# Re-timing the per-head attention pipeline across PE, ScalarE and VectorE: deferred probability transposes, earlier evacuation and q/k norm, three-bank forget-bias build

A Trainium2 kernel in raw Bass, reviewed for correctness before it was run.

## The reference

~~~python
import math
import jax, jax.numpy as jnp
from jax import lax
import numpy as np
D_MODEL = 2048
BATCH = 1
SEQ = 256
DEPTH = 1
CHUNK = 64
Q_BLOCK = 128
FOX_HEADS = 8
FOX_HEAD_DIM = 128
DIFF_HEADS = 8
DIFF_QK_DIM = 64
DIFF_HEAD_DIM = 2 * DIFF_QK_DIM
ROPE_DIM = DIFF_QK_DIM // 4
ROPE_THETA = 500000.0
D_FF = 5504
CONV_WIDTH = 3
EPS = 1e-6
NEG_INF = -1e30
FOX_W = FOX_HEADS * FOX_HEAD_DIM
DIFF_W = DIFF_HEADS * DIFF_HEAD_DIM
MIX_W = FOX_W + DIFF_W
IN_COLS = 3 * FOX_W + FOX_HEADS + 3 * DIFF_W
kernel_name = "hybrid_fox_diffattn_convffn"
def rms_norm(x, g):
    xf = x.astype(jnp.float32)
    y = xf * lax.rsqrt(jnp.mean(xf * xf, axis=-1, keepdims=True) + EPS)
    return (y * g.astype(jnp.float32)).astype(x.dtype)
def partial_rope(x, cos, sin):
    half = ROPE_DIM // 2
    xr, xp = x[..., :ROPE_DIM], x[..., ROPE_DIM:]
    x1, x2 = xr[..., :half], xr[..., half:]
    c = cos[None, :, None, None, :].astype(x.dtype)
    s = sin[None, :, None, None, :].astype(x.dtype)
    rot = jnp.concatenate([x1 * c - x2 * s, x2 * c + x1 * s], axis=-1)
    return jnp.concatenate([rot, xp], axis=-1)
def mixer_layer(x, norm1_g, w_in, b_forget, fox_q_g, fox_k_g, diff_q_g, diff_k_g,
                lam_q1, lam_k1, lam_q2, lam_k2, diff_subln_g, w_out, layer_idx):
    B, S, _ = x.shape
    nb = S // Q_BLOCK
    lambda_init = 0.8 - 0.6 * math.exp(-0.3 * layer_idx)
    h = rms_norm(x, norm1_g)
    proj = h @ w_in
    cuts = [FOX_W, 2 * FOX_W, 3 * FOX_W, 3 * FOX_W + FOX_HEADS,
            3 * FOX_W + FOX_HEADS + DIFF_W, 3 * FOX_W + FOX_HEADS + 2 * DIFF_W]
    fq, fk, fv, flog, dq, dk, dv = jnp.split(proj, cuts, axis=-1)
    pos = jnp.arange(S, dtype=jnp.int32)
    fq = rms_norm(fq.reshape(B, S, FOX_HEADS, FOX_HEAD_DIM), fox_q_g)
    fk = rms_norm(fk.reshape(B, S, FOX_HEADS, FOX_HEAD_DIM), fox_k_g)
    fv = fv.reshape(B, S, FOX_HEADS, FOX_HEAD_DIM)
    log_f = jax.nn.log_sigmoid(flog.astype(jnp.float32) + b_forget.astype(jnp.float32))
    c = jnp.cumsum(log_f, axis=1)
    fq_blk = fq.reshape(B, nb, Q_BLOCK, FOX_HEADS, FOX_HEAD_DIM).transpose(1, 0, 3, 2, 4)
    cq_blk = c.reshape(B, nb, Q_BLOCK, FOX_HEADS).transpose(1, 0, 3, 2)
    fk_h = fk.transpose(0, 2, 1, 3)
    fv_h = fv.transpose(0, 2, 1, 3)
    ck = c.transpose(0, 2, 1)
    inv_freq = ROPE_THETA ** (-jnp.arange(0, ROPE_DIM, 2, dtype=jnp.float32) / ROPE_DIM)
    ang = pos.astype(jnp.float32)[:, None] * inv_freq[None, :]
    cos, sin = jnp.cos(ang), jnp.sin(ang)
    dq = partial_rope(rms_norm(dq.reshape(B, S, DIFF_HEADS, 2, DIFF_QK_DIM), diff_q_g), cos, sin)
    dk = partial_rope(rms_norm(dk.reshape(B, S, DIFF_HEADS, 2, DIFF_QK_DIM), diff_k_g), cos, sin)
    dv_h = dv.reshape(B, S, DIFF_HEADS, DIFF_HEAD_DIM).transpose(0, 2, 1, 3)
    dq_blk = dq.reshape(B, nb, Q_BLOCK, DIFF_HEADS, 2, DIFF_QK_DIM).transpose(1, 0, 3, 4, 2, 5)
    dk_h = dk.transpose(0, 2, 3, 1, 4)
    lam = (jnp.exp(jnp.sum(lam_q1.astype(jnp.float32) * lam_k1.astype(jnp.float32)))
           - jnp.exp(jnp.sum(lam_q2.astype(jnp.float32) * lam_k2.astype(jnp.float32)))
           + lambda_init)
    qpos_blk = pos.reshape(nb, Q_BLOCK)
    fox_scale = FOX_HEAD_DIM ** -0.5
    diff_scale = DIFF_QK_DIM ** -0.5
    def attend_block(args):
        fq_b, cq_b, dq_b, qpos = args
        s_f = jnp.einsum('bhqd,bhkd->bhqk', fq_b, fk_h).astype(jnp.float32) * fox_scale
        s_f = s_f + cq_b[..., :, None] - ck[..., None, :]
        frame_mask = pos[None, :] <= qpos[:, None]
        p_f = jax.nn.softmax(jnp.where(frame_mask, s_f, NEG_INF), axis=-1)
        o_f = jnp.einsum('bhqk,bhkd->bhqd', p_f.astype(fv_h.dtype), fv_h)
        s_d = jnp.einsum('bhcqd,bhckd->bhcqk', dq_b, dk_h).astype(jnp.float32) * diff_scale
        chunk_mask = (pos[None, :] // CHUNK) <= (qpos[:, None] // CHUNK)
        p_d = jax.nn.softmax(jnp.where(chunk_mask, s_d, NEG_INF), axis=-1)
        a_d = p_d[:, :, 0] - lam * p_d[:, :, 1]
        o_d = jnp.einsum('bhqk,bhkd->bhqd', a_d.astype(dv_h.dtype), dv_h)
        o_d = rms_norm(o_d, diff_subln_g) * (1.0 - lambda_init)
        return o_f, o_d
    o_f, o_d = lax.map(attend_block, (fq_blk, cq_blk, dq_blk, qpos_blk))
    o_f = o_f.transpose(1, 0, 3, 2, 4).reshape(B, S, FOX_W)
    o_d = o_d.transpose(1, 0, 3, 2, 4).reshape(B, S, DIFF_W)
    mixed = jnp.concatenate([o_f, o_d], axis=-1)
    return x + mixed @ w_out
def conv_ffn(x, norm2_g, w_up, conv_w, conv_b, w_down):
    h = rms_norm(x, norm2_g)
    u = h @ w_up
    u = lax.conv_general_dilated(
        u, conv_w[:, None, :].astype(u.dtype), window_strides=(1,),
        padding=[(CONV_WIDTH - 1, 0)], dimension_numbers=('NWC', 'WIO', 'NWC'),
        feature_group_count=2 * D_FF) + conv_b
    gate, val = jnp.split(u, 2, axis=-1)
    return x + (jax.nn.silu(gate) * val) @ w_down
def setup_inputs(seed: int = 0) -> dict:
    key = jax.random.key(seed)
    ks = jax.random.split(key, 20)
    f32 = jnp.float32
    nrm = lambda k, shape, s: jax.random.normal(k, shape, f32) * s
    gain = lambda k, shape: 1.0 + 0.02 * jax.random.normal(k, shape, f32)
    return {
        "x": jax.random.normal(ks[0], (BATCH, SEQ, D_MODEL), f32),
        "norm1_g": gain(ks[1], (DEPTH, D_MODEL)),
        "w_in": nrm(ks[2], (DEPTH, D_MODEL, IN_COLS), D_MODEL ** -0.5),
        "b_forget": 3.0 + 0.5 * jax.random.normal(ks[3], (DEPTH, FOX_HEADS), f32),
        "fox_q_g": gain(ks[4], (DEPTH, FOX_HEAD_DIM)),
        "fox_k_g": gain(ks[5], (DEPTH, FOX_HEAD_DIM)),
        "diff_q_g": gain(ks[6], (DEPTH, DIFF_QK_DIM)),
        "diff_k_g": gain(ks[7], (DEPTH, DIFF_QK_DIM)),
        "lam_q1": nrm(ks[8], (DEPTH, DIFF_QK_DIM), 0.1),
        "lam_k1": nrm(ks[9], (DEPTH, DIFF_QK_DIM), 0.1),
        "lam_q2": nrm(ks[10], (DEPTH, DIFF_QK_DIM), 0.1),
        "lam_k2": nrm(ks[11], (DEPTH, DIFF_QK_DIM), 0.1),
        "diff_subln_g": gain(ks[12], (DEPTH, DIFF_HEAD_DIM)),
        "w_out": nrm(ks[13], (DEPTH, MIX_W, D_MODEL), MIX_W ** -0.5),
        "norm2_g": gain(ks[14], (DEPTH, D_MODEL)),
        "w_up": nrm(ks[15], (DEPTH, D_MODEL, 2 * D_FF), D_MODEL ** -0.5),
        "conv_w": nrm(ks[16], (DEPTH, CONV_WIDTH, 2 * D_FF), CONV_WIDTH ** -0.5),
        "conv_b": nrm(ks[17], (DEPTH, 2 * D_FF), 0.02),
        "w_down": nrm(ks[18], (DEPTH, D_FF, D_MODEL), D_FF ** -0.5),
    }
def reference(x, norm1_g, w_in, b_forget, fox_q_g, fox_k_g, diff_q_g, diff_k_g,
              lam_q1, lam_k1, lam_q2, lam_k2, diff_subln_g, w_out, norm2_g,
              w_up, conv_w, conv_b, w_down):
    for l in range(DEPTH):
        x = mixer_layer(x, norm1_g[l], w_in[l], b_forget[l], fox_q_g[l], fox_k_g[l],
                        diff_q_g[l], diff_k_g[l], lam_q1[l], lam_k1[l], lam_q2[l],
                        lam_k2[l], diff_subln_g[l], w_out[l], l)
        x = conv_ffn(x, norm2_g[l], w_up[l], conv_w[l], conv_b[l], w_down[l])
    return x
_drawn_inputs = setup_inputs
def setup_inputs(seed=0):
    import zlib
    import numpy as np
    out = dict(_drawn_inputs(seed))
    spreads = {}
    factors = {'norm1_g': 2.754,
     'fox_q_g': 8.0,
     'fox_k_g': 8.0,
     'diff_q_g': 4.749,
     'diff_k_g': 5.14,
     'lam_k1': 8.0,
     'lam_q2': 8.0,
     'diff_subln_g': 5.8,
     'norm2_g': 4.179,
     'conv_b': 4.385}
    for name, (base, spread) in spreads.items():
        noise = np.random.default_rng([zlib.crc32(name.encode()), seed]).standard_normal(out[name].shape)
        drawn = base * np.exp(spread * noise) if base else spread * noise
        out[name] = __import__('jax').numpy.asarray(drawn.astype(out[name].dtype))
    for name, factor in factors.items():
        out[name] = (out[name] * factor).astype(out[name].dtype)
    return out
~~~

## The kernel before

This version passed the check below.

Parts that the change does not touch are left out, as marked.

~~~python
from contextlib import ExitStack
import numpy as np
import concourse.bass as bass
from concourse import mybir
F32 = mybir.dt.float32
F32R = mybir.dt.float32r
ALU = mybir.AluOpType
ACT = mybir.ActivationFunctionType
AX_X = mybir.AxisListType.X
P = 128
S, D, F = 256, 2048, 5504
H = 8
HD = 128
HEADS = 2 * H
M = S // P
KT = D // P
FT = F // P
QKV = 3 * HD
CHUNK, ROPE_HALF, DQK = 64, 8, 64
EPS = 1e-6
NEG = -1e30
LAMBDA_INIT = 0.2
RING = 4
PW = 1024
W0 = 2 * (QKV + H)
W1 = 2 * QKV
IN_PIECES = 8 * HEADS
OUT_PIECES, UP_PIECES, DOWN_PIECES = KT * KT // 8, 2 * FT * KT // 8, FT * KT // 8
OUT0 = IN_PIECES
UP0 = OUT0 + OUT_PIECES
DOWN0 = UP0 + UP_PIECES
ALL_PIECES = DOWN0 + DOWN_PIECES
OCTET = 8
SROW = P + S
C_ID, C_TRI, C_FM, C_DM, C_COS, C_SIN, C_END = np.cumsum([0, P, 2 * P, SROW, SROW, 64, 64]).tolist()
R_FG, R_DG, R_BF, R_LAM, R_END = np.cumsum([0, 2 * HD, 2 * HD, M * H, 4 * DQK]).tolist()
V_G1, V_G2, V_SG, V_CW, V_END = np.cumsum([0, KT, KT, 1, 8 * FT]).tolist()
B_T, B_S, B_O = 4, 5, 7
FOX_AT = dict(turn=2, scores=3, probs=5, values=6)
DIFF_AT = dict(turn=3, scores=4, probs=7)
TRAIL_AT = dict(values=0, norm=1)
OUT_AT = dict(turn=1, scores=2, probs=4, values=5)
def hybrid_layer_kernel(nc, xT_d, w0_d, win_d, wrest_d, const_d, sel_d, row_d, vec_d, out_d):
    with ExitStack() as ctx:
        def sb(name, cols, dt=F32, parts=P, stack=ctx):
            return stack.enter_context(nc.sbuf_tensor(name, [parts, cols], dt))
        def sem(name):
            return ctx.enter_context(nc.semaphore(name))
        ps = ctx.enter_context(nc.psum_tensor("ps", [P, 8 * 512], F32))
        raw = sb("raw", RING * PW)
# ... lines 51 to 68 left out
        with ExitStack() as att:
# ... lines 70 to 74 left out
            const = sa("const", C_END)
            sel = sa("sel", H * P, F32, H)
            row = sa("row", R_END)
            ones_sub = sa("ones_sub", P)
# ... lines 79 to 82 left out
            qn = sa("qn", M * 2 * HD)
            ss, ss2, rs, rsg, nt8 = [sa(n, 8) for n in ("ss", "ss2", "rs", "rsg", "nt8")]
            rms_in, r1g, nt1 = [sa(n, M) for n in ("rms_in", "r1g", "nt1")]
            oms = sa("oms", S)
            org = sa("org", S)
            rope = sa("rope", 4 * 64)
            qkT = sa("qkT", 512)
# ... lines 90 to 103 left out
            z = sa("z", 6 * M * H)
            cT = sa("cT", S, F32, H)
            cq = sa("cq", M * H)
            sg = sa("sg", 1)
        a_s = sb("a_s", FT * 2 * S, F32R)
# ... lines 109 to 113 left out
        r1_in, r1_ln, r1_guess, r1_sq, r1_half = [sem("r1_" + n) for n in ("in", "ln", "guess", "sq", "half")]
        rstd_in, rstd_ln, rstd_guess, rstd_sq = [sem("rstd_" + n) for n in ("in", "ln", "guess", "sq")]
        ors_in, ors_ln, ors_guess, ors_sq, ors_half = [sem("ors_" + n) for n in ("in", "ln", "guess", "sq", "half")]
        r2_in, r2_ln, r2_guess, r2_sq, r2_half = [sem("r2_" + n) for n in ("in", "ln", "guess", "sq", "half")]
        xhi_ready, xs_ready = sem("xhi_ready"), sem("xs_ready")
# ... lines 119 to 131 left out
        z_abs, z_ln = sem("z_abs"), sem("z_ln")
        cbc_mm, bias_built, head_bias = sem("cbc_mm"), sem("bias_built"), sem("head_bias")
        xu_done, x1_done, x1hi_done, x1sq_done = sem("xu_done"), sem("x1_done"), sem("x1hi_done"), sem("x1sq_done")
        x1sum_done, h2_ready, rms2_mm, r2_ready = sem("x1sum_done"), sem("h2_ready"), sem("rms2_mm"), sem("r2_ready")
# ... lines 136 to 141 left out
        def f32(ap):
            return ap.bitcast(F32)
        def slot(t, s, n=PW, at=0):
            return t[:, s * PW + at:s * PW + at + n]
        def tile(t, i, n=S, width=S, at=0):
            return t[:, bass.ds(i * width + at, n)]
        ident = const[:, C_ID:C_ID + P]
        block = ctx.enter_context(nc.Block())
# ... lines 150 to 177 left out
        def _(pe):
# ... lines 179 to 192 left out
            def transposes(f, kind):
# ... lines 194 to 197 left out
                last.then_inc(tp_done, 1)
            def scores(f, kind):
                pe.wait_ge(qkT_ready, f)
                for c in range(1 if kind == "fox" else 2):
                    rows = slice(0, P) if kind == "fox" else slice(c * DQK, (c + 1) * DQK)
                    pe.matmul(bank(B_S + c, 0, P), qkT[rows, 0:P], qkT[rows, S:S + P], start=True, stop=True,
                              skip_group_check=True)
                    last = pe.matmul(bank(B_S + c, P, S), qkT[rows, P:S], qkT[rows, S:2 * S], start=True, stop=True,
                                     skip_group_check=True)
                last.then_inc(s_done, 1)
            def prob_transposes(f, kind):
                pe.wait_ge(p_ready, f)
                src = s_sb if kind == "fox" else pd
                for i in range(3):
                    last = pe.transpose(bank(B_T, i * P, P), src[:, i * P:(i + 1) * P], ident)
                last.then_inc(pt_done, 1)
            def values(f, p, first=False):
                pe.wait_ge(pT_ready, f)
                if not first:
                    pe.wait_ge(mixlo_done, f - 1)
                v = [qkv[:, (p * M + m) * QKV + 2 * HD:(p * M + m + 1) * QKV] for m in range(M)]
# ... lines 219 to 225 left out
            def forget_sums():
# ... lines 227 to 229 left out
                tri, tri_ones = const[:, C_TRI:C_TRI + P], const[:, C_TRI:C_TRI + 2 * P]
                rows = ps[0:H, 0:S]
                pe.matmul(rows, nlf[0], tri_ones, start=True, stop=False, skip_group_check=True)
                pe.matmul(rows[:, P:S], nlf[1], tri, start=False, stop=True, skip_group_check=True)
                pe.matmul(bank(0, S, H), tri, nlf[0], start=True, stop=True, skip_group_check=True)
                pe.matmul(bank(0, S + H, H), tri, nlf[1], start=True, stop=False, skip_group_check=True)
                pe.matmul(bank(0, S + H, H), ones_one[:], nlf[0], start=False, stop=True,
                          skip_group_check=True).then_inc(c_mm, 1)
            def forget_rows(h):
                if h == 0:
                    pe.wait_ge(sel_landed, 16)
                    pe.wait_ge(c_copied, 1)
                if h >= 2:
                    pe.wait_ge(bias_built, h - 1)
                pe.matmul(bank(1 - h % 2, 0, S), sel[:, h * P:(h + 1) * P], cT[:], start=True, stop=True,
                          skip_group_check=True).then_inc(cbc_mm, 1)
            def attention_steps(f, p, kind, b, at, first=False):
                if b == at["turn"]:
                    transposes(f, kind)
                if b == at["scores"]:
                    scores(f, kind)
                if b == at["probs"]:
                    prob_transposes(f, kind)
                if b == at.get("values"):
                    values(f, p)
                if first and b == 2:
                    forget_sums()
                if first and 3 <= b <= 6:
                    forget_rows(2 * (b - 3))
                    forget_rows(2 * (b - 3) + 1)
            def trailing_steps(f, p, b, first=False):
                if b == TRAIL_AT["values"]:
                    values(f - 1, p, first)
                if b == TRAIL_AT["norm"]:
                    subln_sums(f - 1)
            def frame(f, par, kind, trail=False, first=False, second=False):
                W = QKV + H if kind is None else QKV
                for b in range(8):
                    pe.wait_ge(split_done, f * 8 + (b + 1))
                    if b == 0 and kind is not None and not first:
                        pe.wait_ge(evac_done, f * 4 - 4)
                    if b == 0 and second:
                        pe.wait_ge(bias_built, H)
                    for k2 in range(2):
                        kt = 2 * b + k2
                        if kind is None:
                            pe.wait_ge(xs_ready, kt + 1)
                        last = mm3_tokens(par, W, kt, b % RING, k2)
                    last.then_inc(piece_used, 1)
                    if trail:
                        trailing_steps(f, par, b, first=second)
                    if kind is not None:
                        attention_steps(f, 1 - par, kind, b, FOX_AT if kind == "fox" else DIFF_AT, first)
            frame(0, 0, None)
            pe.wait_ge(xsum_ready, 1)
# ... lines 285 to 289 left out
            pe.wait_ge(const_landed, 16)
            frame(1, 1, "diff", first=True)
            frame(2, 0, "diff", trail=True, second=True)
            frame(3, 1, "diff", trail=True)
            with pe.Fori(2, H // 2) as i:
                frame(i * 2, 0, "diff", trail=True)
                frame(i * 2 + 1, 1, "diff", trail=True)
            frame(H, 0, "diff", trail=True)
            frame(H + 1, 1, "fox", trail=True)
            with pe.Fori(H // 2 + 1, H) as i:
                frame(i * 2, 0, "fox")
                frame(i * 2 + 1, 1, "fox")
            for b in range(8):
                pe.wait_ge(split_done, OUT0 + b + 1)
                for t in range(8):
                    kt, n = 2 * b + t // 4, t % 4
                    if b == 0 and t == 0:
                        pe.wait_ge(mixlo_done, HEADS - 1)
                        pe.wait_ge(evac_done, 4 * (HEADS - 1))
                    if b == 0 and t == 2:
                        pe.wait_ge(evac_done, 4 * HEADS)
                    if kt == KT - 1 and n == 0:
                        pe.wait_ge(mixlo_done, HEADS)
                    mxt = mixed[:, kt * 2 * S:(kt + 1) * 2 * S]
                    last = mm3_features(n, b % RING, t, mxt, mxt[:, 0:S], kt == 0, kt == KT - 1)
                last.then_inc(piece_used, 1)
                attention_steps(HEADS, 1, "fox", b, OUT_AT)
            def out_pair(i, first):
                for b in range(4):
                    pe.wait_ge(split_done, i * 4 + (OUT0 + 8 + b + 1))
                    if b % 2 == 0 and not first:
                        pe.wait_ge(x1_done, i * 2 + (3 + b // 2))
                    for t in range(8):
# ... lines 323 to 329 left out
            def up_pair(i, first):
                for b in range(4):
                    pe.wait_ge(split_done, i * 4 + (UP0 + b + 1))
                    if b % 2 == 0 and not first:
                        pe.wait_ge(v_sum if b else g_sum, i)
                    for t in range(8):
                        kt = 8 * (b % 2) + t
                        if first and b < 2:
                            pe.wait_ge(h2_ready, kt + 1)
                        hs = xs[:, kt * 2 * S:(kt + 1) * 2 * S]
                        last = mm3_features(6 + b // 2, b, t, hs, hs[:, 0:S], kt == 0, kt == KT - 1)
                    last.then_inc(piece_used, 1)
                    if first and b == 1:
                        pe.wait_ge(x1sum_done, KT)
                        pe.matmul(bank(0, 0, S), ones_mean[:], accx[:, 0:S], start=True, stop=True,
# ... lines 345 to 348 left out
            def down_piece(d, kt, s, edge=None):
# ... lines 350 to 353 left out
                for n in range(OCTET):
                    if edge == "start0" and n == 6:
                        pe.wait_ge(g_sum, FT)
                        pe.wait_ge(v_sum, FT)
# ... lines 358 to 379 left out
        def _(act):
# ... lines 381 to 385 left out
            def x_hi(kt):
                if kt % 4 == 0:
                    act.wait_ge(x_landed[kt // 4], 16)
                act.activation(xs[:, kt * 2 * S:kt * 2 * S + S], xT[:, kt * S:(kt + 1) * S], ACT.Copy,
                               scale=vec[:, V_G1 + kt:V_G1 + kt + 1]).then_inc(xhi_ready, 1)
            def evacuate(f, par, n=QKV):
                act.wait_ge(piece_used, f * 8 + 8)
                for m in range(M):
                    act.activation(sq[:, m * 2 * HD:(m + 1) * 2 * HD], bank(2 * par + m, 0, 2 * HD),
                                   ACT.Square, scale=r1[:, m:m + 1]).then_inc(evac_done, 1)
                for m in range(M):
                    act.activation(qkv[:, (par * M + m) * QKV:(par * M + m + 1) * QKV], bank(2 * par + m, 0, QKV),
                                   ACT.Copy, scale=r1[:, m:m + 1]).then_inc(evac_done, 1)
            def guess_rsqrt(y, x, x_ready, ln_done, guess, count):
                act.wait_ge(x_ready, count)
                act.activation(y, x, ACT.Ln).then_inc(ln_done, 1)
# ... lines 402 to 406 left out
            def exps(f, kind):
                act.wait_ge(negmax_done, f)
                for c in range(1 if kind == "fox" else 2):
                    for qb in range(2):
                        lo, n = c * SROW + qb * P, P * (1 + qb)
                        i = 2 * c + qb
                        last = act.activation(s_sb[:, lo:lo + n], s_sb[:, lo:lo + n], ACT.Exp, bias=nmx[:, i:i + 1],
                                              accum_out=lsum[:, i:i + 1])
                last.then_inc(exp_done, 1)
            def copy_pT(f):
                act.wait_ge(pt_done, f)
                act.activation(pT[:], bank(B_T, 0, SROW), ACT.Copy).then_inc(pT_ready, 1)
            def mix_hi(f, kind):
                act.wait_ge(pv_done if kind == "fox" else onorm_done, f)
                src = bank(B_O, 0, S) if kind == "fox" else on[:]
                act.activation(tile(mixed, f - 1, S, 2 * S), src, ACT.Copy).then_inc(mixhi_done, 1)
            def square_o(f):
                act.wait_ge(pv_done, f)
                act.activation(osq[:], bank(B_O, 0, S), ACT.Square).then_inc(osq_done, 1)
            def attention_steps(f, kind, b, at):
                if b == at["turn"]:
                    copy_qkT(f)
                if b == at["scores"] + 1:
                    exps(f, kind)
                if b == at["probs"]:
                    copy_pT(f)
                if b == at.get("values"):
                    mix_hi(f, kind)
            def trailing_steps(f, b):
                if b == TRAIL_AT["values"]:
                    square_o(f - 1)
                if b == TRAIL_AT["norm"] + 1:
                    guess_rsqrt(org[:], oms[:], ors_in, ors_ln, ors_guess, f - 1)
                    mix_hi(f - 1, "diff")
            def frame(f, par, kind, trail=False, first=False, last=False):
                if kind is not None:
                    n = 4 if kind == "fox" else 8
                    guess_rsqrt(rsg[:, 0:n], ss2[:, 0:n], rstd_in, rstd_ln, rstd_guess, f)
                for b in range(8):
                    if kind is None and b < 4:
                        x_hi(8 + 2 * b)
                        x_hi(9 + 2 * b)
                    w = PW if last and b >= 4 else W0 if kind is None and b < 4 else W1
                    split_hi(f * 8 + (b + 4), b % RING, f * 2 + (2 + b // 4), w)
                    if trail:
                        trailing_steps(f, b)
                    if kind is not None:
                        attention_steps(f, kind, b, FOX_AT if kind == "fox" else DIFF_AT)
                    if first and b == 1:
                        act.wait_ge(z_abs, 1)
                        act.activation(z[:, 3 * M * H:4 * M * H], z[:, 2 * M * H:3 * M * H], ACT.Exp).then_inc(z_exp, 1)
                        act.wait_ge(z_exp, 1)
                        act.activation(z[:, 4 * M * H:5 * M * H], z[:, 3 * M * H:4 * M * H], ACT.Ln,
                                       bias=1.0).then_inc(z_ln, 1)
                if kind is None:
                    act.wait_ge(lam_sums, 2)
                    act.activation(lams[:, 2:4], lams[:, 0:2], ACT.Exp).then_inc(lam_exp, 1)
                    guess_rsqrt(r1g[:], rms_in[:], r1_in, r1_ln, r1_guess, 1)
                    act.wait_ge(r1_ready, 1)
                evacuate(f, par)
                if kind is None:
                    for m in range(M):
                        act.activation(z[:, m * H:(m + 1) * H], bank(m, QKV, H), ACT.Copy,
                                       scale=r1[:, m:m + 1]).then_inc(z_evac, 1)
            act.preload_act_table_set("natural_log_exp_and_others")
            act.wait_ge(vec_landed, 16)
            for b in range(4):
                x_hi(2 * b)
                x_hi(2 * b + 1)
                split_hi(b, b, 1, W0, free=False)
            frame(0, 0, None)
            frame(1, 1, "diff", first=True)
            with act.Fori(1, H // 2) as i:
                frame(i * 2, 0, "diff", trail=True)
                frame(i * 2 + 1, 1, "diff", trail=True)
            frame(H, 0, "diff", trail=True)
            frame(H + 1, 1, "fox", trail=True)
            with act.Fori(H // 2 + 1, H - 1) as i:
                frame(i * 2, 0, "fox")
                frame(i * 2 + 1, 1, "fox")
            frame(HEADS - 2, 0, "fox")
            frame(HEADS - 1, 1, "fox", last=True)
            def x1_parts(n, par, first=False):
                if not first:
                    act.wait_ge(x1sum_done, n - 1)
                act.wait_ge(x1_done, n + 1)
                act.activation(tile(xs, n, S, 2 * S), tile(xT, n), ACT.Copy,
                               scale=tile(vec, n, 1, 1, V_G2)).then_inc(x1hi_done, 1)
                act.activation(sqt[:, par * S:(par + 1) * S], tile(xT, n), ACT.Square).then_inc(x1sq_done, 1)
            guess_rsqrt(rsg[:, 0:4], ss2[:, 0:4], rstd_in, rstd_ln, rstd_guess, HEADS)
            for b in range(8):
                split_hi(OUT0 + b + 4, b % RING, OUT0 // RING + 2 + b // 4)
                attention_steps(HEADS, "fox", b, OUT_AT)
            for n in range(4):
                x1_parts(n, n % 2, n < 2)
            with act.Fori(0, (KT - 4) // 2) as i:
                for b in range(4):
                    split_hi(i * 4 + (OUT0 + 8 + b + 4), b, i + (OUT0 // RING + 4))
                    if b % 2:
# ... lines 506 to 512 left out
            def copy_lo(i, b, gate, first):
                if not first:
                    act.wait_ge(g_sum if gate else v_sum, i)
                lo = 0 if gate else S
                act.activation(lo_t[:, lo:lo + S], bank(6 + (not gate), S, S), ACT.Copy).then_inc(g_lo if gate else v_lo, 1)
            def act_hi(i):
                act.wait_ge(a_done, i + 1)
                act.activation(tile(a_s, i, S, 2 * S), a_t[:], ACT.Copy).then_inc(a_hi, 1)
            def up_frame(i, first):
                for b in range(4):
                    split_hi(i * 4 + (UP0 + b + 4), b, i + (UP0 // RING + 2))
                    if b == 0 and not first:
                        conv_tap2(i - 1, False)
                    if b == 1:
                        if first:
                            guess_rsqrt(sqt[:, 0:S], ms2, r2_in, r2_ln, r2_guess, 1)
                        copy_lo(i, b, True, first)
                        if not first:
                            act_hi(i - 1)
                    if b == 2:
                        conv_tap2(i, True)
                    if b == 3:
                        act.wait_ge(g_y, i + 1)
                        if not first:
                            act.wait_ge(a_done, i)
                        act.activation(silu_t[:], y1_t[:, 0:S], ACT.Silu).then_inc(g_silu, 1)
# ... lines 539 to 554 left out
        def _(dve):
# ... lines 556 to 565 left out
            def newton(out, x, y, t, guess, count, sq_done, half_done, done):
# ... lines 567 to 571 left out
                dve.scalar_tensor_tensor(out=out, in0=t, scalar=1.5, in1=y, op0=ALU.add, op1=ALU.mult).then_inc(done, 1)
            def norm_qk(f, p, kind):
                n = 4 if kind == "fox" else 8
                w = 2 * M * HD // n
# ... lines 576 to 578 left out
                dve.wait_ge(sumsq_done, f)
                dve.tensor_scalar(ss2[:, 0:n], ss[:, 0:n], float(w * EPS), None, ALU.add).then_inc(rstd_in, 1)
                newton(rs[:, 0:n], ss2[:, 0:n], rsg[:, 0:n], nt8[:, 0:n], rstd_guess, f, rstd_sq, rstd_half, rstd_done)
                dve.wait_ge(rstd_done, f)
                dve.wait_ge(evac_done, f * 4)
# ... lines 584 to 607 left out
            def normalise(f, kind):
# ... lines 609 to 612 left out
                if kind == "fox":
                    for qb in range(2):
                        lo, w = qb * P, P * (1 + qb)
                        last = dve.tensor_scalar(s_sb[:, lo:lo + w], s_sb[:, lo:lo + w], rl[:, qb:qb + 1], None, ALU.mult)
                    last.then_inc(p_ready, 1)
                    return
                dve.tensor_scalar(rll[:], rl[:, 2:4], lams[:, 1:2], None, ALU.mult).then_inc(lrecip_done, 1)
                dve.wait_ge(lrecip_done, f)
                for qb in range(2):
                    lo, w = SROW + qb * P, P * (1 + qb)
                    last = dve.tensor_scalar(s_sb[:, lo:lo + w], s_sb[:, lo:lo + w], rll[:, qb:qb + 1], None, ALU.mult)
                last.then_inc(map2_done, 1)
                dve.wait_ge(map2_done, f)
                for qb in range(2):
                    lo, w = qb * P, P * (1 + qb)
                    last = dve.scalar_tensor_tensor(out=pd[:, lo:lo + w], in0=s_sb[:, lo:lo + w], scalar=rl[:, qb:qb + 1],
                                                    in1=s_sb[:, SROW + lo:SROW + lo + w], op0=ALU.mult,
                                                    op1=ALU.subtract)
                last.then_inc(p_ready, 1)
            def norm_o(f):
                dve.wait_ge(ors_mm, f)
                dve.tensor_scalar(oms[:], bank(B_O, S, S), EPS, None, ALU.add).then_inc(ors_in, 1)
                newton(ors[:], oms[:], org[:], osq[:], ors_guess, f, ors_sq, ors_half, ors_done)
                dve.wait_ge(ors_done, f)
                dve.scalar_tensor_tensor(out=on[:], in0=bank(B_O, 0, S), scalar=sg[:], in1=ors[:], op0=ALU.mult,
                                         op1=ALU.mult).then_inc(onorm_done, 1)
            def mix_lo(f, kind):
                dve.wait_ge(mixhi_done, f)
                src = bank(B_O, 0, S) if kind == "fox" else on[:]
                dve.tensor_tensor(tile(mixed, f - 1, S, 2 * S, S), src, f32(tile(mixed, f - 1, S, 2 * S)),
                                  ALU.subtract).then_inc(mixlo_done, 1)
            def forget_bias(h):
                dve.wait_ge(cbc_mm, h + 1)
                for qb in range(2):
                    lo, w = qb * P, P * (1 + qb)
                    last = dve.scalar_tensor_tensor(out=bias[:, h * SROW + lo:h * SROW + lo + w],
                                                    in0=bank(1 - h % 2, 0, w), scalar=cq[:, qb * H + h:qb * H + h + 1],
                                                    in1=const[:, C_FM + lo:C_FM + lo + w], op0=ALU.subtract,
                                                    op1=ALU.add)
                last.then_inc(bias_built, 1)
            def z_part(i):
                return z[:, i * M * H:(i + 1) * M * H]
            def attention_steps(f, kind, b, at, first=False):
                if b == at["scores"]:
                    row_maxima(f, kind)
                if b == at["scores"] + (1 if kind == "fox" else 2):
                    normalise(f, kind)
                if b == at.get("values"):
                    mix_lo(f, kind)
                if first and b == 1:
                    dve.wait_ge(z_ln, 1)
                    dve.tensor_tensor(z_part(5), z_part(4), z_part(0), ALU.subtract).then_inc(nlf_ready, 1)
                if first and b == 2:
                    dve.wait_ge(c_mm, 1)
                    dve.tensor_copy(cT[:], ps[0:H, 0:S])
                    dve.tensor_copy(cq[:], bank(0, S, M * H)).then_inc(c_copied, 1)
                    dve.wait_ge(c_copied, 1)
                if first and 3 <= b <= 6:
                    forget_bias(2 * (b - 3))
                    forget_bias(2 * (b - 3) + 1)
            def trailing_steps(f, b):
                if b == TRAIL_AT["norm"] + 1:
                    norm_o(f - 1)
                    mix_lo(f - 1, "diff")
            def frame(f, p, kind, trail=False, first=False, last=False):
                if kind is not None:
                    norm_qk(f, p, kind)
                if first:
                    dve.wait_ge(z_evac, M)
                    dve.tensor_tensor(z_part(1), z_part(0), row[:, R_BF:R_BF + M * H], ALU.add).then_inc(z_step, 1)
                    dve.wait_ge(z_step, 1)
                    dve.tensor_scalar(z_part(3), z_part(1), -1.0, None, ALU.mult).then_inc(z_step, 1)
                    dve.wait_ge(z_step, 2)
                    dve.tensor_tensor(z_part(2), z_part(1), z_part(3), ALU.min)
                    dve.tensor_scalar(z_part(0), z_part(1), 0.0, None, ALU.min).then_inc(z_abs, 1)
                for b in range(8):
                    if kind is None and b < 4:
                        x_lo(8 + 2 * b)
                        x_lo(9 + 2 * b)
                    w = PW if last and b >= 4 else W0 if kind is None and b < 4 else W1
                    split_lo(f * 8 + (b + 4), b % RING, w)
                    if trail:
                        trailing_steps(f, b)
                    if kind is not None:
                        attention_steps(f, kind, b, FOX_AT if kind == "fox" else DIFF_AT, first)
            dve.memset(ones_mean[:], 1.0 / D).then_inc(ones_set, 1)
            dve.memset(ones_sub[:], 1.0 / HD)
            dve.memset(ones_one[:], 1.0)
            dve.memset(u_t[:, 0:2], 0.0)
            dve.memset(u_t[:, S + 2:S + 4], 0.0).then_inc(pad_set, 1)
            for b in range(4):
                if b == 0:
                    dve.wait_ge(vec_landed, 16)
                x_lo(2 * b)
                x_lo(2 * b + 1)
                split_lo(b, b, W0)
            frame(0, 0, None)
            dve.wait_ge(row_landed, 16)
            dve.tensor_scalar(row[:, R_FG + HD:R_FG + 2 * HD], row[:, R_FG + HD:R_FG + 2 * HD], float(HD) ** 0.5, None,
                              ALU.mult)
            dve.tensor_scalar(row[:, R_DG + HD:R_DG + 2 * HD], row[:, R_DG + HD:R_DG + 2 * HD], float(DQK) ** 0.5, None,
                              ALU.mult)
            dve.tensor_scalar(sg[:], vec[:, V_SG:V_SG + 1], 1.0 - LAMBDA_INIT, None, ALU.mult)
            for c in range(2):
                q, k = R_LAM + 2 * c * DQK, R_LAM + (2 * c + 1) * DQK
                dve.tensor_tensor_reduce(out=lamt[:, c * DQK:(c + 1) * DQK], in0=row[:, q:q + DQK], in1=row[:, k:k + DQK],
                                         scale=1.0, scalar=0.0, op0=ALU.mult, op1=ALU.add,
                                         accum_out=lams[:, c:c + 1]).then_inc(lam_sums, 1)
            dve.wait_ge(rms1_mm, 1)
            dve.tensor_scalar(rms_in[:, 0:M], bank(B_O, 0, M), EPS, None, ALU.add).then_inc(r1_in, 1)
            newton(r1[:], rms_in[:, 0:M], r1g[:], nt1[:], r1_guess, 1, r1_sq, r1_half, r1_ready)
            dve.wait_ge(lam_exp, 1)
            dve.tensor_tensor(lams[:, 0:1], lams[:, 2:3], lams[:, 3:4], ALU.subtract).then_inc(par_step, 1)
            dve.wait_ge(par_step, 1)
            dve.tensor_scalar(lams[:, 1:2], lams[:, 0:1], LAMBDA_INIT, None, ALU.add).then_inc(lam_ready, 1)
            dve.wait_ge(lam_ready, 1)
            dve.wait_ge(const_landed, 16)
            frame(1, 0, "diff", first=True)
            with dve.Fori(1, H // 2) as i:
                frame(i * 2, 1, "diff", trail=True)
                frame(i * 2 + 1, 0, "diff", trail=True)
            frame(H, 1, "diff", trail=True)
            frame(H + 1, 0, "fox", trail=True)
            with dve.Fori(H // 2 + 1, H - 1) as i:
                frame(i * 2, 1, "fox")
                frame(i * 2 + 1, 0, "fox")
            frame(HEADS - 2, 1, "fox")
            frame(HEADS - 1, 0, "fox", last=True)
            def x1_tile(n, b, par):
                dve.tensor_tensor(xu[:, par * S:(par + 1) * S], bank(b, S, S), tile(xT, n), ALU.add).then_inc(xu_done, 1)
                dve.wait_ge(xu_done, n + 1)
                dve.tensor_tensor(tile(xT, n), bank(b, 0, S), xu[:, par * S:(par + 1) * S], ALU.add).then_inc(x1_done, 1)
            def x1_lo(n):
                dve.wait_ge(x1hi_done, n + 1)
                dve.scalar_tensor_tensor(out=tile(xs, n, S, 2 * S, S), in0=tile(xT, n), scalar=tile(vec, n, 1, 1, V_G2),
                                         in1=f32(tile(xs, n, S, 2 * S)), op0=ALU.mult,
                                         op1=ALU.subtract).then_inc(h2_ready, 1)
            norm_qk(HEADS, 1, "fox")
            for b in range(8):
                split_lo(OUT0 + b + 4, b % RING)
                attention_steps(HEADS, "fox", b, OUT_AT)
            dve.wait_ge(piece_used, OUT0 + 8)
            for n in range(4):
                x1_tile(n, n, n % 2)
                if n:
                    x1_lo(n - 1)
            x1_lo(3)
            with dve.Fori(0, (KT - 4) // 2) as i:
                for b in range(4):
                    split_lo(i * 4 + (OUT0 + 8 + b + 4), b)
# ... lines 763 to 766 left out
            def sum_halves(i, gate, first):
                off = 0 if gate else S
                dve.wait_ge(g_lo if gate else v_lo, i + 1)
                if not first:
                    dve.wait_ge(g_u if gate else v_u, i)
                dve.tensor_tensor(s_t[:, off:off + S], bank(6 + (not gate), 0, S), lo_t[:, off:off + S],
                                  ALU.add).then_inc(g_sum if gate else v_sum, 1)
            def conv_taps(i, gate):
# ... lines 775 to 790 left out
            def up_frame(i, first):
                for b in range(4):
                    split_lo(i * 4 + (UP0 + b + 4), b)
                    if b == 0 and not first:
                        conv_taps(i - 1, False)
                        gate_times_value(i - 1)
                    if b == 1:
# ... lines 798 to 801 left out
                        sum_halves(i, True, first)
                        if not first:
                            act_lo(i - 1)
                    if b == 2:
# ... lines 806 to 840 left out
        def _(pool):
            pool.dma_start(vec[:], vec_d).then_inc(vec_landed, 16)
            pool.dma_start(row[:], row_d.partition_broadcast(P)).then_inc(row_landed, 16)
            pool.dma_start(const[:], const_d).then_inc(const_landed, 16)
            pool.dma_start(sel[:], sel_d).then_inc(sel_landed, 16)
            step = 0
            for c in range(4):
# ... lines 848 to 877 left out
            with pool.Fori(1, H + 1) as f:
                rotate(f)
            pool.wait_ge(bias_built, 1)
            pool.tensor_copy(hbias[:], bias[:, 0:SROW]).then_inc(head_bias, H + 1)
            with pool.Fori(1, H) as h:
                pool.wait_ge(bias_built, h + 1)
                pool.wait_ge(rowmax_done, h + H)
                pool.tensor_copy(hbias[:], tile(bias, h, SROW, SROW)).then_inc(head_bias, 1)
# ... lines 886 to 899 left out
            def scale_up(i, gate, first):
                off, u = (0, 2) if gate else (S, S + 4)
                pool.wait_ge(g_sum if gate else v_sum, i + 1)
                if not first:
                    pool.wait_ge(g_y if gate else v_y, i)
                pool.tensor_tensor(u_t[:, u:u + S], s_t[:, off:off + S], r2bc[:], ALU.mult).then_inc(g_u if gate else v_u, 1)
# ... lines 906 to 910 left out
def lay_out(x, norm1_g, w_in, b_forget, fox_q_g, fox_k_g, diff_q_g, diff_k_g, lam_q1, lam_k1, lam_q2, lam_k2,
            diff_subln_g, w_out, norm2_g, w_up, conv_w, conv_b, w_down):
    f = np.ascontiguousarray
    rows = lambda a: a[0].reshape(KT, P, -1)
    w = np.asarray(w_in)[0]
    fw = H * HD
    cut = [w[:, i * fw:(i + 1) * fw] for i in range(3)] + [w[:, 3 * fw + H + i * fw:3 * fw + H + (i + 1) * fw] for i in range(3)]
    flog = w[:, 3 * fw:3 * fw + H]
    def head(j):
# ... lines 920 to 923 left out
        return a.reshape(8, 2, P, -1).transpose(0, 2, 1, 3).reshape(8, P, -1)
    win = np.concatenate([head(j) for j in range(1, HEADS)]).reshape(-1, W1)
    wo = np.asarray(w_out)[0].reshape(KT, P, KT, P)
    wo = np.concatenate([wo[H:], wo[:H]])
# ... lines 928 to 940 left out
    trig = lambda fn: np.tile(fn(ang).astype(np.float32).reshape(M, P, 1, ROPE_HALF), (1, 1, 4, 1)).transpose(1, 0, 2, 3).reshape(P, -1)
# ... lines 942 to 953 left out
def kernel(**inputs):
# ... lines 955 to 958 left out
    args = [nc.dram_tensor("in_" + n, a.shape, F32, kind="ExternalInput").ap() for n, a in arrays.items()]
    out = nc.dram_tensor("out", (D, S), F32, kind="ExternalOutput").ap()
# ... lines 961 to 964 left out
~~~

## The change

The change moves each head's attention steps so that no engine waits long on another inside a frame. The diff heads' probability transposes move into the next frame, ahead of values and the sub-layer norm. ScalarE evacuates a projection and VectorE normalises the next head's q and k at block 7, before that block's split, and VectorE's latency-critical steps run before `split_lo` instead of after it. The forget-gate rows rotate over three PSUM banks instead of two and are built three heads per block.

~~~diff
--- before.py
+++ after.py
@@ -35,11 +35,13 @@
 C_ID, C_TRI, C_FM, C_DM, C_COS, C_SIN, C_END = np.cumsum([0, P, 2 * P, SROW, SROW, 64, 64]).tolist()
 R_FG, R_DG, R_BF, R_LAM, R_END = np.cumsum([0, 2 * HD, 2 * HD, M * H, 4 * DQK]).tolist()
 V_G1, V_G2, V_SG, V_CW, V_END = np.cumsum([0, KT, KT, 1, 8 * FT]).tolist()
 B_T, B_S, B_O = 4, 5, 7
+FORGET_BANKS = (1, 7, 0)
 FOX_AT = dict(turn=2, scores=3, probs=5, values=6)
-DIFF_AT = dict(turn=3, scores=4, probs=7)
-TRAIL_AT = dict(values=0, norm=1)
+DIFF_AT = dict(turn=3, scores=4)
+TRAIL_AT = dict(probs=0, values=1, norm=2)
+FORGET_AT = dict(sums=3, rows=4)
 OUT_AT = dict(turn=1, scores=2, probs=4, values=5)
 def hybrid_layer_kernel(nc, xT_d, w0_d, win_d, wrest_d, const_d, sel_d, row_d, vec_d, out_d):
     with ExitStack() as ctx:
         def sb(name, cols, dt=F32, parts=P, stack=ctx):
@@ -238,27 +240,29 @@
             def forget_rows(h):
                 if h == 0:
                     pe.wait_ge(sel_landed, 16)
                     pe.wait_ge(c_copied, 1)
-                if h >= 2:
-                    pe.wait_ge(bias_built, h - 1)
-                pe.matmul(bank(1 - h % 2, 0, S), sel[:, h * P:(h + 1) * P], cT[:], start=True, stop=True,
+                if h >= 3:
+                    pe.wait_ge(bias_built, h - 2)
+                pe.matmul(bank(FORGET_BANKS[h % 3], 0, S), sel[:, h * P:(h + 1) * P], cT[:], start=True, stop=True,
                           skip_group_check=True).then_inc(cbc_mm, 1)
             def attention_steps(f, p, kind, b, at, first=False):
                 if b == at["turn"]:
                     transposes(f, kind)
                 if b == at["scores"]:
                     scores(f, kind)
-                if b == at["probs"]:
+                if b == at.get("probs"):
                     prob_transposes(f, kind)
                 if b == at.get("values"):
                     values(f, p)
-                if first and b == 2:
+                if first and b == FORGET_AT["sums"]:
                     forget_sums()
-                if first and 3 <= b <= 6:
-                    forget_rows(2 * (b - 3))
-                    forget_rows(2 * (b - 3) + 1)
+                if first and b >= FORGET_AT["rows"]:
+                    for h in range(3 * (b - FORGET_AT["rows"]), min(H, 3 * (b - FORGET_AT["rows"]) + 3)):
+                        forget_rows(h)
             def trailing_steps(f, p, b, first=False):
+                if b == TRAIL_AT["probs"]:
+                    prob_transposes(f - 1, "diff")
                 if b == TRAIL_AT["values"]:
                     values(f - 1, p, first)
                 if b == TRAIL_AT["norm"]:
                     subln_sums(f - 1)
@@ -425,34 +429,40 @@
                 act.activation(osq[:], bank(B_O, 0, S), ACT.Square).then_inc(osq_done, 1)
             def attention_steps(f, kind, b, at):
                 if b == at["turn"]:
                     copy_qkT(f)
-                if b == at["scores"] + 1:
+                if b == at["scores"]:
                     exps(f, kind)
-                if b == at["probs"]:
+                if b == at.get("probs"):
                     copy_pT(f)
                 if b == at.get("values"):
                     mix_hi(f, kind)
             def trailing_steps(f, b):
+                if b == TRAIL_AT["probs"]:
+                    copy_pT(f - 1)
                 if b == TRAIL_AT["values"]:
                     square_o(f - 1)
+                if b == TRAIL_AT["norm"]:
+                    guess_rsqrt(org[:], oms[:], ors_in, ors_ln, ors_guess, f - 1)
                 if b == TRAIL_AT["norm"] + 1:
-                    guess_rsqrt(org[:], oms[:], ors_in, ors_ln, ors_guess, f - 1)
                     mix_hi(f - 1, "diff")
-            def frame(f, par, kind, trail=False, first=False, last=False):
-                if kind is not None:
-                    n = 4 if kind == "fox" else 8
-                    guess_rsqrt(rsg[:, 0:n], ss2[:, 0:n], rstd_in, rstd_ln, rstd_guess, f)
+            def head_norm(f, kind):
+                n = 4 if kind == "fox" else 8
+                guess_rsqrt(rsg[:, 0:n], ss2[:, 0:n], rstd_in, rstd_ln, rstd_guess, f)
+            def frame(f, par, kind, next_kind, trail=False, first=False, last=False):
                 for b in range(8):
+                    if b == 7 and kind is not None:
+                        evacuate(f, par)
+                        head_norm(f + 1, next_kind)
                     if kind is None and b < 4:
                         x_hi(8 + 2 * b)
                         x_hi(9 + 2 * b)
                     w = PW if last and b >= 4 else W0 if kind is None and b < 4 else W1
                     split_hi(f * 8 + (b + 4), b % RING, f * 2 + (2 + b // 4), w)
+                    if kind is not None:
+                        attention_steps(f, kind, b, FOX_AT if kind == "fox" else DIFF_AT)
                     if trail:
                         trailing_steps(f, b)
-                    if kind is not None:
-                        attention_steps(f, kind, b, FOX_AT if kind == "fox" else DIFF_AT)
                     if first and b == 1:
                         act.wait_ge(z_abs, 1)
                         act.activation(z[:, 3 * M * H:4 * M * H], z[:, 2 * M * H:3 * M * H], ACT.Exp).then_inc(z_exp, 1)
                         act.wait_ge(z_exp, 1)
@@ -462,39 +472,38 @@
                     act.wait_ge(lam_sums, 2)
                     act.activation(lams[:, 2:4], lams[:, 0:2], ACT.Exp).then_inc(lam_exp, 1)
                     guess_rsqrt(r1g[:], rms_in[:], r1_in, r1_ln, r1_guess, 1)
                     act.wait_ge(r1_ready, 1)
-                evacuate(f, par)
-                if kind is None:
+                    evacuate(f, par)
                     for m in range(M):
                         act.activation(z[:, m * H:(m + 1) * H], bank(m, QKV, H), ACT.Copy,
                                        scale=r1[:, m:m + 1]).then_inc(z_evac, 1)
+                    head_norm(f + 1, next_kind)
             act.preload_act_table_set("natural_log_exp_and_others")
             act.wait_ge(vec_landed, 16)
             for b in range(4):
                 x_hi(2 * b)
                 x_hi(2 * b + 1)
                 split_hi(b, b, 1, W0, free=False)
-            frame(0, 0, None)
-            frame(1, 1, "diff", first=True)
+            frame(0, 0, None, "diff")
+            frame(1, 1, "diff", "diff", first=True)
             with act.Fori(1, H // 2) as i:
-                frame(i * 2, 0, "diff", trail=True)
-                frame(i * 2 + 1, 1, "diff", trail=True)
-            frame(H, 0, "diff", trail=True)
-            frame(H + 1, 1, "fox", trail=True)
+                frame(i * 2, 0, "diff", "diff", trail=True)
+                frame(i * 2 + 1, 1, "diff", "diff", trail=True)
+            frame(H, 0, "diff", "fox", trail=True)
+            frame(H + 1, 1, "fox", "fox", trail=True)
             with act.Fori(H // 2 + 1, H - 1) as i:
-                frame(i * 2, 0, "fox")
-                frame(i * 2 + 1, 1, "fox")
-            frame(HEADS - 2, 0, "fox")
-            frame(HEADS - 1, 1, "fox", last=True)
+                frame(i * 2, 0, "fox", "fox")
+                frame(i * 2 + 1, 1, "fox", "fox")
+            frame(HEADS - 2, 0, "fox", "fox")
+            frame(HEADS - 1, 1, "fox", "fox", last=True)
             def x1_parts(n, par, first=False):
                 if not first:
                     act.wait_ge(x1sum_done, n - 1)
                 act.wait_ge(x1_done, n + 1)
                 act.activation(tile(xs, n, S, 2 * S), tile(xT, n), ACT.Copy,
                                scale=tile(vec, n, 1, 1, V_G2)).then_inc(x1hi_done, 1)
                 act.activation(sqt[:, par * S:(par + 1) * S], tile(xT, n), ACT.Square).then_inc(x1sq_done, 1)
-            guess_rsqrt(rsg[:, 0:4], ss2[:, 0:4], rstd_in, rstd_ln, rstd_guess, HEADS)
             for b in range(8):
                 split_hi(OUT0 + b + 4, b % RING, OUT0 // RING + 2 + b // 4)
                 attention_steps(HEADS, "fox", b, OUT_AT)
             for n in range(4):
@@ -628,11 +637,12 @@
                     last = dve.scalar_tensor_tensor(out=pd[:, lo:lo + w], in0=s_sb[:, lo:lo + w], scalar=rl[:, qb:qb + 1],
                                                     in1=s_sb[:, SROW + lo:SROW + lo + w], op0=ALU.mult,
                                                     op1=ALU.subtract)
                 last.then_inc(p_ready, 1)
-            def norm_o(f):
+            def mean_square_o(f):
                 dve.wait_ge(ors_mm, f)
                 dve.tensor_scalar(oms[:], bank(B_O, S, S), EPS, None, ALU.add).then_inc(ors_in, 1)
+            def norm_o(f):
                 newton(ors[:], oms[:], org[:], osq[:], ors_guess, f, ors_sq, ors_half, ors_done)
                 dve.wait_ge(ors_done, f)
                 dve.scalar_tensor_tensor(out=on[:], in0=bank(B_O, 0, S), scalar=sg[:], in1=ors[:], op0=ALU.mult,
                                          op1=ALU.mult).then_inc(onorm_done, 1)
@@ -645,39 +655,41 @@
                 dve.wait_ge(cbc_mm, h + 1)
                 for qb in range(2):
                     lo, w = qb * P, P * (1 + qb)
                     last = dve.scalar_tensor_tensor(out=bias[:, h * SROW + lo:h * SROW + lo + w],
-                                                    in0=bank(1 - h % 2, 0, w), scalar=cq[:, qb * H + h:qb * H + h + 1],
+                                                    in0=bank(FORGET_BANKS[h % 3], 0, w), scalar=cq[:, qb * H + h:qb * H + h + 1],
                                                     in1=const[:, C_FM + lo:C_FM + lo + w], op0=ALU.subtract,
                                                     op1=ALU.add)
                 last.then_inc(bias_built, 1)
             def z_part(i):
                 return z[:, i * M * H:(i + 1) * M * H]
-            def attention_steps(f, kind, b, at, first=False):
+            def before_split(f, kind, b, at, trail=False):
+                if trail and b == TRAIL_AT["norm"]:
+                    mean_square_o(f - 1)
+                if trail and b == TRAIL_AT["norm"] + 2:
+                    mix_lo(f - 1, "diff")
                 if b == at["scores"]:
                     row_maxima(f, kind)
                 if b == at["scores"] + (1 if kind == "fox" else 2):
                     normalise(f, kind)
+            def after_split(f, kind, b, at, trail=False, first=False):
+                if trail and b == TRAIL_AT["norm"]:
+                    norm_o(f - 1)
                 if b == at.get("values"):
                     mix_lo(f, kind)
                 if first and b == 1:
                     dve.wait_ge(z_ln, 1)
                     dve.tensor_tensor(z_part(5), z_part(4), z_part(0), ALU.subtract).then_inc(nlf_ready, 1)
-                if first and b == 2:
+                if first and b == FORGET_AT["sums"]:
                     dve.wait_ge(c_mm, 1)
                     dve.tensor_copy(cT[:], ps[0:H, 0:S])
                     dve.tensor_copy(cq[:], bank(0, S, M * H)).then_inc(c_copied, 1)
                     dve.wait_ge(c_copied, 1)
-                if first and 3 <= b <= 6:
-                    forget_bias(2 * (b - 3))
-                    forget_bias(2 * (b - 3) + 1)
-            def trailing_steps(f, b):
-                if b == TRAIL_AT["norm"] + 1:
-                    norm_o(f - 1)
-                    mix_lo(f - 1, "diff")
-            def frame(f, p, kind, trail=False, first=False, last=False):
-                if kind is not None:
-                    norm_qk(f, p, kind)
+                if first and b >= FORGET_AT["rows"]:
+                    for h in range(3 * (b - FORGET_AT["rows"]), min(H, 3 * (b - FORGET_AT["rows"]) + 3)):
+                        forget_bias(h)
+            def frame(f, p, kind, next_kind, trail=False, first=False, last=False):
+                at = FOX_AT if kind == "fox" else DIFF_AT
                 if first:
                     dve.wait_ge(z_evac, M)
                     dve.tensor_tensor(z_part(1), z_part(0), row[:, R_BF:R_BF + M * H], ALU.add).then_inc(z_step, 1)
                     dve.wait_ge(z_step, 1)
@@ -689,13 +701,15 @@
                     if kind is None and b < 4:
                         x_lo(8 + 2 * b)
                         x_lo(9 + 2 * b)
                     w = PW if last and b >= 4 else W0 if kind is None and b < 4 else W1
+                    if kind is not None:
+                        before_split(f, kind, b, at, trail)
+                        if b == 7:
+                            norm_qk(f + 1, 1 - p, next_kind)
                     split_lo(f * 8 + (b + 4), b % RING, w)
-                    if trail:
-                        trailing_steps(f, b)
                     if kind is not None:
-                        attention_steps(f, kind, b, FOX_AT if kind == "fox" else DIFF_AT, first)
+                        after_split(f, kind, b, at, trail, first)
             dve.memset(ones_mean[:], 1.0 / D).then_inc(ones_set, 1)
             dve.memset(ones_sub[:], 1.0 / HD)
             dve.memset(ones_one[:], 1.0)
             dve.memset(u_t[:, 0:2], 0.0)
@@ -705,9 +719,9 @@
                     dve.wait_ge(vec_landed, 16)
                 x_lo(2 * b)
                 x_lo(2 * b + 1)
                 split_lo(b, b, W0)
-            frame(0, 0, None)
+            frame(0, 0, None, "diff")
             dve.wait_ge(row_landed, 16)
             dve.tensor_scalar(row[:, R_FG + HD:R_FG + 2 * HD], row[:, R_FG + HD:R_FG + 2 * HD], float(HD) ** 0.5, None,
                               ALU.mult)
             dve.tensor_scalar(row[:, R_DG + HD:R_DG + 2 * HD], row[:, R_DG + HD:R_DG + 2 * HD], float(DQK) ** 0.5, None,
@@ -726,19 +740,20 @@
             dve.wait_ge(par_step, 1)
             dve.tensor_scalar(lams[:, 1:2], lams[:, 0:1], LAMBDA_INIT, None, ALU.add).then_inc(lam_ready, 1)
             dve.wait_ge(lam_ready, 1)
             dve.wait_ge(const_landed, 16)
-            frame(1, 0, "diff", first=True)
+            norm_qk(1, 0, "diff")
+            frame(1, 0, "diff", "diff", first=True)
             with dve.Fori(1, H // 2) as i:
-                frame(i * 2, 1, "diff", trail=True)
-                frame(i * 2 + 1, 0, "diff", trail=True)
-            frame(H, 1, "diff", trail=True)
-            frame(H + 1, 0, "fox", trail=True)
+                frame(i * 2, 1, "diff", "diff", trail=True)
+                frame(i * 2 + 1, 0, "diff", "diff", trail=True)
+            frame(H, 1, "diff", "fox", trail=True)
+            frame(H + 1, 0, "fox", "fox", trail=True)
             with dve.Fori(H // 2 + 1, H - 1) as i:
-                frame(i * 2, 1, "fox")
-                frame(i * 2 + 1, 0, "fox")
-            frame(HEADS - 2, 1, "fox")
-            frame(HEADS - 1, 0, "fox", last=True)
+                frame(i * 2, 1, "fox", "fox")
+                frame(i * 2 + 1, 0, "fox", "fox")
+            frame(HEADS - 2, 1, "fox", "fox")
+            frame(HEADS - 1, 0, "fox", "fox", last=True)
             def x1_tile(n, b, par):
                 dve.tensor_tensor(xu[:, par * S:(par + 1) * S], bank(b, S, S), tile(xT, n), ALU.add).then_inc(xu_done, 1)
                 dve.wait_ge(xu_done, n + 1)
                 dve.tensor_tensor(tile(xT, n), bank(b, 0, S), xu[:, par * S:(par + 1) * S], ALU.add).then_inc(x1_done, 1)
@@ -746,12 +761,12 @@
                 dve.wait_ge(x1hi_done, n + 1)
                 dve.scalar_tensor_tensor(out=tile(xs, n, S, 2 * S, S), in0=tile(xT, n), scalar=tile(vec, n, 1, 1, V_G2),
                                          in1=f32(tile(xs, n, S, 2 * S)), op0=ALU.mult,
                                          op1=ALU.subtract).then_inc(h2_ready, 1)
-            norm_qk(HEADS, 1, "fox")
             for b in range(8):
+                before_split(HEADS, "fox", b, OUT_AT)
                 split_lo(OUT0 + b + 4, b % RING)
-                attention_steps(HEADS, "fox", b, OUT_AT)
+                after_split(HEADS, "fox", b, OUT_AT)
             dve.wait_ge(piece_used, OUT0 + 8)
             for n in range(4):
                 x1_tile(n, n, n % 2)
                 if n:
~~~

## The check

The check is the build for the chip, then a run in the instruction-level simulator with its race detector on. The run must end, and the outputs must be finite and agree with the reference within bounds. The ways it can end:

A. it passes
B. a data race: two accesses to the same memory (SBUF, PSUM or DRAM) that nothing orders, a PSUM bank conflict among them
C. a semaphore race: a wait that different increments can meet, or an increment or clear that is not ordered with a wait and can change what the wait sees
D. deadlock or hang: instructions wait on each other for ever, whether the build finds the cycle, the simulator stops, or the run times out
E. NaN or inf turns up in an output or on the way
F. wrong values: finite, but they differ from the reference by more than the check allows
G. a read of memory that was never written or still holds another tile's data, or an access out of bounds
H. the build refuses the kernel: no space, an operand or instruction that the hardware rules do not allow, or a check of the builder such as low-precision accumulation
I. the chip stops the program with an error

## The review, before the run

Some helper bodies are not shown (`transposes`, `row_maxima`, parts of `norm_qk`, `newton` and the splits). They are unchanged, so what matters is whether their waits still have producers that come early enough.

**Deadlock, diff frame f with trail.**
- Block 0: PE `prob_transposes(f - 1)` waits for `p_ready`, set by VectorE in frame f-1, block 6. ScalarE `copy_pT(f - 1)` follows.
- Block 1: `values` waits for `pT_ready`, then `square_o` runs.
- Block 2: `subln_sums` needs `osq_done`. VectorE `mean_square_o` needs `ors_mm`, ScalarE's guess needs `ors_in`, and `norm_o` runs after the split.
- Block 3: `copy_qkT(f)`, then `mix_hi(f - 1)` on `onorm_done`.
- Block 4: VectorE runs `mix_lo`, then `row_maxima` on `s_done`. ScalarE runs `split_hi` before `exps`, so `split_lo` is not held by `exps`.
- Splits run four pieces ahead. PE block 4 needs piece 8f+4, split in VectorE block 0, so VectorE waiting on PE's same block before its split closes no cycle.

**Block 7.** `evacuate` waits for `piece_used` 8f+8. That needs piece 8f+7, split in block 3. `norm_qk(f + 1)` waits for that evacuation, and `head_norm(f + 1)` waits for its `rstd_in`. No step returns to a later split.

**Frame 9 (fox with trail).** PE block 2 runs `subln_sums(8)`, then `transposes(9)`. ScalarE block 3 runs `exps(9)`, then `mix_hi(8)`. VectorE block 4 runs `mix_lo(8)`, then `normalise(9)`. The increments of `mixhi_done`, `mixlo_done`, `pv_done` and `pt_done` stay in head order.

**Counts.** `head_norm` runs for 1 in frame 0 and 2..16 in frames 1..15. `norm_qk` runs for 1 explicitly and 2..16 inside frames, with `1 - p` giving the old parity. Frame 8 passes `"fox"`. Trail covers frames 2..9 on all three engines, so diff heads 1..8 each get one transpose and one copy.

**Forget banks.** h = 0..7 use banks 1,7,0,1,7,0,1,7 on both engines. From h = 3, `pe.wait_ge(bias_built, h - 2)` means head h-3 has been read. Bank 0 also holds the sums, but h = 0 has already waited for `c_copied`. Bank 7 held the frame 0 mean square, which VectorE read long before `c_copied`. Frame 2 waits for `bias_built` = H before banks 0 and 1 and the first `values` reuse anything. Blocks 4, 5 and 6 build 3, 3 and 2 heads, and block 7's range is empty.

**Buffers reused.**
- Bank 4: `scores` waited for `qkT_ready` before the probability transposes, and `values` waited for `pT_ready` before the next q/k transposes.
- Banks 5 and 6: `scores(f)` comes after PE's `p_ready` f-1 wait.
- Bank 7: `values` waits for `mixlo_done` of the previous head, which follows `norm_o`.
- `pd`: rewritten in block 6, after ScalarE consumed `pt_done` f-1 and VectorE waited for `exp_done` f.
- `qn`: rewritten at block 7. VectorE has waited for `s_done` f, which follows the transposes.
- `qkv`: V of head f-1 is read in PE block 1. `evacuate(f)` over the same parity waits for block 7.
- `sq`: `norm_qk(f)` observes `sumsq_done` before the split that lets frame f finish.
- `osq` as Newton scratch: the next `square_o` follows `pv_done`, then `mixlo_done` f-1.

**Same-engine dependencies.** `oms` to Newton passes through ScalarE's guess, and `on` to `mix_lo` passes through `mixhi_done`. No self-wait was removed.

**Output phase.** `OUT_AT` now puts `exps` at 2 and `normalise` at 3 before probs at 4. `mixlo_done` 16 comes from block 5, before PE needs it in block 7.

**PSUM flags and numerics.** `forget_rows` uses `start=True`, which the Trainium skill's "PSUM — Partial Sum Buffer" says clears the bank's written bits in the quadrants it writes. The arithmetic is unchanged.

Least trust: the block-7 handshake between `evacuate`, `norm_qk(f + 1)` and `head_norm(f + 1)`, because `norm_qk`'s first waits are hidden. Any wait on frame f work is met by then.

A 88%, B 5%, C 1%, D 3%, E 0.5%, F 1%, G 0.5%, H 0.9%, I 0.1%

Forecast: A

## The result

The version passed the check.

## Why

No earlier try or left-out variant is shown, so the explanation rests on the code and on the passing run. The slips below are reasoned and not run.

**Block 7.** ScalarE's `evacuate(f, par)` waits for `f * 8 + 8` used pieces. Piece 8f+7 is split by `split_lo(f * 8 + (b + 4), b % RING, w)` at b = 3, so PE can finish the frame before VectorE reaches `norm_qk(f + 1, 1 - p, next_kind)`. ScalarE's `head_norm(f + 1, next_kind)` then waits on `rstd_in` from that `norm_qk`. Had `norm_qk` stood ahead of the split in block 3, VectorE would wait for an evacuation that needs the piece it had not yet split.

**Frame 9, the mixed frame.** This ordering is narrow.
- In block 3 ScalarE runs `exps(9)` and only then `mix_hi(8)`. `exps(9)` needs `negmax_done`, which by its name follows VectorE's `row_maxima(9)` (body left out), also in block 3.
- VectorE's `mix_lo` comes at `TRAIL_AT["norm"] + 2`, which is block 4, after `row_maxima(9)`.
- With `+ 1` there, `before_split` would put `mix_lo(8)` first in block 3. VectorE would wait for `mix_hi(8)`, held behind `exps(9)`, which waits for the `row_maxima` behind `mix_lo`. That is a deadlock in frame 9 only: in diff frames `scores` is block 4 and `mix_hi` has already run in block 3.

**Forget banks.** PE and VectorE both index `FORGET_BANKS[h % 3]`, giving 1, 7, 0, 1, 7, 0, 1, 7. `pe.wait_ge(bias_built, h - 2)` from h = 3 means head h-3, the last user of that bank, has been read. A wait one lower would leave the old read and the new write unordered. The sums in bank 0 are covered by `pe.wait_ge(c_copied, 1)` at h = 0. Frame 2's `pe.wait_ge(bias_built, H)` covers the next use of banks 0, 1 and 7.

**Deferred probabilities.** PE's `prob_transposes(f - 1, "diff")` in block 0 waits for `p_ready` from VectorE's block 6 one frame earlier. It writes bank 4 after `scores` waited for `qkT_ready`. `values` waits for `pT_ready` in block 1, before the q/k transposes rewrite bank 4 in block 3 (block 2 in frame 9). `pd` is rewritten in block 6, after those transposes.

**Counts and parity.** `head_norm` serves heads 1 to 16, and `norm_qk` serves 1 explicitly and 2 to 16 from frames 1 to 15. Frame 15 on VectorE has p = 0, so `1 - p` equals the old explicit parity 1. Frame H passes `"fox"`. Passing `"diff"` would have normalised head 9 in groups of 64 instead of 128.

**Not settled.** The bodies of `row_maxima`, `copy_qkT`, `subln_sums` and the splits, and parts of `transposes`, `norm_qk`, `newton` and `guess_rsqrt`, are left out. The pass shows their waits fit the new order but does not name them. No timing is shown, so whether the new schedule is faster is open.

## On a chip

Nothing from a chip is shown. The Trainium skill's "PSUM — Partial Sum Buffer" says two engines touching one bank and quadrant at once raise an error on the chip, so a run there rests on the same semaphore ordering of the rotated banks that the code gives. Whether the stalls really shrink on the chip rests on nothing shown.

## The review in hindsight

The forecast was right. What decided it was following the pieces in numbers: "That needs piece 8f+7, split in block 3", which closes the block-7 handshake, together with the count of `head_norm` and `norm_qk` over heads 1 to 16 and the bank list 1,7,0,1,7,0,1,7 against `bias_built`.

One argument was thin. For frame 9 the review lists the order of `exps(9)`, `mix_hi(8)`, `mix_lo(8)` and `normalise(9)`, but then concludes only that the increments stay in head order. It does not say that `row_maxima(9)` must precede `mix_lo(8)` on VectorE, nor that one block is the whole margin. That spot deserved the "least trust" label at least as much as block 7, since its order of calls is visible and a shift of one block would have closed a cycle.

## What to carry to other kernels

When steps are moved between blocks of a software pipeline, write each engine's order for every kind of iteration, and check the mixed one, where two schedules meet, on its own. A wait that is safe in the regular iterations can close a cycle there. When a buffer rotation grows from two to three, check that producer and consumer use the same index and that the release count has moved with the depth. For a step moved ahead of the work that feeds a later stage, find which trip supplies the last input it needs, with real numbers.
